# A change to a kernel

A Trainium2 kernel in raw Bass. Each change is traced through the code before it is run; then its result is given, and at the end why.

## The inputs

From the reference program:

~~~python
D_MODEL = 1024
BATCH = 1
SEQ = 2048
DEPTH = 1
D_MIX = D_MODEL
D_POOL = D_MIX // 2
POOL_WINDOWS = (2, 4, 8, 16)
N_POOL_GROUPS = len(POOL_WINDOWS)
POOL_GROUP = D_POOL // N_POOL_GROUPS
D_CONV = D_MIX - D_POOL
CONV_WIDTH = 3
D_PROJ = D_POOL + 3 * D_CONV
N_EXPERTS = 16
N_EXPERT_GROUPS = 4
EXPERTS_PER_GROUP = N_EXPERTS // N_EXPERT_GROUPS
TOP_K = 2
D_EXPERT = D_MODEL // 2
EXPERT_BLOCK = 128
ALPHA = float((2 * DEPTH) ** 0.25)
BETA = float((8 * DEPTH) ** -0.25)
LN_EPS = 1e-5
kernel_name = "hybrid_pool_conv_grouped_moe_deepnorm"
_drawn_inputs = setup_inputs
def setup_inputs(seed: int = 0) -> dict:
    key = jax.random.key(seed)
    ks = jax.random.split(key, 20)
    f32 = jnp.float32
    nrm = lambda k, shape: jax.random.normal(k, shape, f32)
    return {
        "x": nrm(ks[0], (BATCH, SEQ, D_MODEL)),
        "ln_in_g": 1.0 + 0.02 * nrm(ks[1], (D_MODEL,)),
        "ln_in_b": 0.02 * nrm(ks[2], (D_MODEL,)),
        "w_in": nrm(ks[3], (DEPTH, D_MODEL, D_PROJ)) * D_MODEL ** -0.5,
        "pool_w": nrm(ks[4], (DEPTH, N_POOL_GROUPS, POOL_GROUP, POOL_GROUP)) * POOL_GROUP ** -0.5,
        "pool_scale": 1.0 + 0.1 * nrm(ks[5], (DEPTH, D_POOL)),
        "conv_w": nrm(ks[6], (DEPTH, CONV_WIDTH, D_CONV)) * CONV_WIDTH ** -0.5,
        "conv_b": 0.02 * nrm(ks[7], (DEPTH, D_CONV)),
        "w_out": nrm(ks[8], (DEPTH, D_MIX, D_MODEL)) * (D_MIX ** -0.5 * BETA),
        "ln1_g": 1.0 + 0.02 * nrm(ks[9], (DEPTH, D_MODEL)),
        "ln1_b": 0.02 * nrm(ks[10], (DEPTH, D_MODEL)),
        "w_router": nrm(ks[11], (D_MODEL, N_EXPERTS)) * D_MODEL ** -0.5,
        "router_bias": 0.01 * nrm(ks[12], (N_EXPERTS,)),
        "exp_w1": nrm(ks[13], (DEPTH, N_EXPERTS, D_MODEL, D_EXPERT)) * D_MODEL ** -0.5,
        "exp_w3": nrm(ks[14], (DEPTH, N_EXPERTS, D_MODEL, D_EXPERT)) * D_MODEL ** -0.5,
        "exp_w2": nrm(ks[15], (DEPTH, N_EXPERTS, D_EXPERT, D_MODEL)) * (D_EXPERT ** -0.5 * BETA),
        "ln2_g": 1.0 + 0.02 * nrm(ks[16], (DEPTH, D_MODEL)),
        "ln2_b": 0.02 * nrm(ks[17], (DEPTH, D_MODEL)),
    }
def setup_inputs(seed=0):
    import zlib
    import numpy as np
    out = dict(_drawn_inputs(seed))
    spreads = {}
    factors = {}
    for name, (base, spread) in spreads.items():
        noise = np.random.default_rng([zlib.crc32(name.encode()), seed]).standard_normal(out[name].shape)
        drawn = base * np.exp(spread * noise) if base else spread * noise
        out[name] = __import__('jax').numpy.asarray(drawn.astype(out[name].dtype))
    for name, factor in factors.items():
        out[name] = (out[name] * factor).astype(out[name].dtype)
    return out
~~~

## The kernel

This version passes the check below. Parts that the changes do not touch are left out, as marked.

~~~python
from contextlib import ExitStack
import numpy as np
import concourse.bass as bass
import concourse.mybir as mybir
F32 = mybir.dt.float32
F32R = mybir.dt.float32r
F16 = mybir.dt.float16
I32 = mybir.dt.int32
U32 = mybir.dt.uint32
ACT = mybir.ActivationFunctionType
ALU = mybir.AluOpType
AX = mybir.AxisListType
P = 128
SEQ = 2048
D = 1024
KT = D // P
CHUNK = 512
NCH = SEQ // CHUNK
TPC = CHUNK // P
NT = SEQ // P
# ... lines 21 to 24 left out
NE = 16
NEG = 4
EPG = NE // NEG
DE = 512
FT = DE // P
# ... lines 30 to 37 left out
NB = 48
NBP = NB + 1
CAP = SEQ // P
COLS = NE * CAP
NONE = float(SEQ)
ROW = D + NE
ALIGN = 128
PHASE = 512
class Chain:
    def __init__(self, eng, sem):
        self.eng, self.sem, self.n = eng, sem, 0
    def mark(self, ins):
        ins.then_inc(self.sem, 1)
# ... lines 51 to 54 left out
    def link(self, ins):
        self.need(self.mark(ins))
def carry(eng, sem):
    eng.sem_inc(sem, 1)
def build(nc, x, ln_in_g, ln_in_b, w_in, pool_w, pool_scale, conv_w, conv_b, w_out, ln1_g, ln1_b,
          w_router, router_bias, exp_w1, exp_w3, exp_w2, ln2_g, ln2_b, out):
    h0_dram = nc.dram_tensor("h0_scratch", (SEQ, D), F32).ap()
    h1_dram = nc.dram_tensor("h1_scratch", (SEQ, ROW), F32).ap()
# ... lines 63 to 69 left out
    with ExitStack() as ctx:
        def sb(name, shape, dt=F32):
            return ctx.enter_context(nc.sbuf_tensor(name, shape, dt))
        def sem(name):
            return ctx.enter_context(nc.semaphore(name))
# ... lines 75 to 85 left out
        iota_c = sb("iota_c", [P, COLS], F16)
        upper = sb("upper", [P, P], F16)
        ones = sb("ones", [P, P], F16)
        lists = sb("lists", [P, 2, COLS], F16)
        seen = sb("seen", [P, NE], F16)
        ids = sb("ids", [P, NT])
# ... lines 92 to 147 left out
        class Routing:
            def __init__(self, c, work, keep, rows, cols):
# ... lines 150 to 165 left out
                self.mask = keep(n("mask"), te, F16)
# ... lines 167 to 174 left out
                self.col = keep(n("col"), [P, 2, TPC])
                self.row = keep(n("row"), [P, 2, TPC])
                self.hot_r = rows(n("hot_r"), [P, 2, TPC, P], F16)
                self.hot_c = cols(n("hot_c"), [P, 2, TPC, COLS], F16)
# ... lines 179 to 185 left out
        rt = [Routing(0, within("h1t", 4 * D), within("sum_b", ext), within("sum_a", ext), within("h1t", 4 * D)),
              Routing(1, within("h1t", 4 * D), within("sum_b", ext), within("sum_a", ext), within("h1t", 4 * D)),
              Routing(2, within("h1t", 4 * D), spare, spare, spare),
              Routing(3, last_r, last_r, last_r, last_r)]
        r = last_r
# ... lines 191 to 197 stand in the diff
        row_1 = r("row_1", [P, NE])
        cnt = r("cnt", [P, NE])
        nblk = r("nblk", [P, NE])
        end = r("end", [P, NE])
# ... lines 202 to 210 left out
        xt0_hi = e("xt0_hi", [P, KT, P], F32R)
        xt0_lo = e("xt0_lo", [P, KT, P], F32R)
        h1t_b = Place(ring_lo_end - 4 * 2 * UNIT, ring_lo_end)("h1t_b", [P, KT, P])
# ... lines 214 to 218 left out
        xt_hi = e("xt_hi", [P, KT, P], F32R)
        xt_lo = e("xt_lo", [P, KT, P], F32R)
        act_a = e("act_a", [P, DE])
        hid = e("hid", [P, DE])
        ht_hi = e("ht_hi", [P, FT, P], F32R)
        ht_lo = e("ht_lo", [P, FT, P], F32R)
        srow = e("srow", [P, D])
# ... lines 226 to 235 left out
        table = e("table", [P, 3, NBP], I32)
        gate = e("gate", [P, NBP])
        gat_now = e("gat_now", [P, 1], U32)
# ... lines 239 to 250 left out
        acc = [ctx.enter_context(nc.psum_tensor(f"acc{i}", [P, 512], F32)) for i in range(4)]
        aux = ctx.enter_context(nc.psum_tensor("aux", [P, 512], F32))
        tp = [ctx.enter_context(nc.psum_tensor(f"tp{i}", [P, 4, P], F32)) for i in range(2)]
        logits = ctx.enter_context(nc.psum_tensor("logits", [P, 512], F32))
# ... lines 255 to 305 left out
        s_dve = sem("dve_chain")
# ... lines 307 to 318 left out
        s_hot2 = sem("second_column_hots")
        s_lst2 = sem("second_column_done")
# ... lines 321 to 328 left out
        s_gn = sem("gather_index")
# ... lines 330 to 335 left out
        s_w2 = sem("w2_used")
        s_silu = sem("silu_done")
        s_hid = sem("hid_rows")
# ... lines 339 to 341 left out
        s_y = sem("y_rows")
# ... lines 343 to 349 left out
        s_plist = sem("columns_ready")
# ... lines 351 to 353 left out
        s_fst = sem("final_stats")
# ... lines 355 to 417 left out
        def _(pe):
            def three(dst, w_hi, w_lo, x_hi, x_lo, start, stop):
                nc.tensor.matmul(dst, w_hi, x_hi, start=start, stop=False)
                nc.tensor.matmul(dst, w_hi, x_lo, start=False, stop=False)
                return nc.tensor.matmul(dst, w_lo, x_hi, start=False, stop=stop)
            def unit_cols(slot, lo, n):
                return [a[:, slot, lo:lo + n] for a in (ring_hi, ring_lo)]
            def section(slot, which, bank, cols=slice(0, CHUNK), ks=range(KT)):
                for k in ks:
                    w = unit_cols(slot, (2 * k + which) * P, P)
                    mm = three(acc[bank][:, cols], *w, ht_v[0][:, k, cols], ht_v[1][:, k, cols], k == 0, k == KT - 1)
                return mm
            def first_units():
                for h in range(2):
                    pe.wait_ge(s_trlo, 4 * h + 4)
                    cols = slice(h * 2 * P, (h + 1) * 2 * P)
                    for j in range(2):
                        for which in range(2):
# ... lines 436 to 444 left out
                            mm = section(j, which, bank, cols, range(KT // 2, KT))
                            if h == 1:
                                mm.then_inc(s_sec[bank], 1)
                            elif bank == 2:
                                tr_tile(0, 2)
            def transpose_tile(rows, sem_out, banks=tp):
                for b in range(2):
                    for q in range(4):
                        k = 4 * b + q
                        mm = nc.tensor.transpose(banks[b][:, q, :], rows[:, k * P:(k + 1) * P], ident[:])
                    mm.then_inc(sem_out, 1)
            def tr_tile(c, t):
# ... lines 457 to 461 left out
                transpose_tile(hres[:, t, :] if isinstance(c, int) and c == 0 else hrow[:, t % 2, :], s_tr,
                               first_banks[t] if isinstance(c, int) and c == 0 else tp)
            def pool_map(c, g):
# ... lines 465 to 472 left out
                three(aux[:], pw_hi[:, g, :], pw_lo[:, g, :], mix_v[0][:, g, :], mix_v[1][:, g, :], True, True)\
# ... lines 474 to 479 left out
            def route_tile(c, t):
                pe.wait_ge(s_h1tc, (c * TPC + t + 1) * 2)
                tile = (c * TPC + t)
                dst = logits[:, bass.ds(tile * NE, NE)]
                for k in range(KT):
# ... lines 485 to 491 stand in the diff
                rm = rt[c].mask
                if c == 0:
                    pe.wait_ge(s_kset, N_SET)
                pe.wait_ge(s_mask, c + 1)
                if last:
                    pe.wait_ge(s_room, 1)
                nc.tensor.matmul(before.rearrange("p (t e) -> p t e", e=NE), ones[:],
                                 seen[:].unsqueeze(1).to_broadcast([P, TPC, NE]), start=True, stop=False)
                for t in range(1, TPC):
                    nc.tensor.matmul(before[:, t * NE:], ones[:], rm[:, 0:TPC - t, :].rearrange("p t e -> p (t e)"),
                                     start=False, stop=False)
                mm = nc.tensor.matmul(before, upper[:], rm[:].rearrange("p t e -> p (t e)"), start=False, stop=True)
                if last:
                    nc.tensor.matmul(counts, ones[:], seen[:], start=True, stop=False)
                    for t in range(TPC):
                        mm = nc.tensor.matmul(counts, ones[:], rm[:, t, :], start=False, stop=t == TPC - 1)
                mm.then_inc(s_pre, 1)
            def h1_ready(t):
                pe.wait_ge(s_h1, LAST * TPC + t + 1)
                if t == 1:
                    pe.wait_ge(s_res, NCH * 2 * TPC - TPC + 2)
                elif t >= 2:
                    pe.wait_ge(s_h1tc, (LAST * TPC + t - 1) * 2)
            def h1_last(t, k):
                mm = nc.tensor.transpose(last_banks[t % 2][k // 4][:, k % 4, :], hres[:, t, k * P:(k + 1) * P], ident[:])
                if k % 4 == 3:
                    mm.then_inc(s_h1t, 1)
            def route_last(t, k):
                if k % 4 == 0:
                    pe.wait_ge(s_h1tc, (LAST * TPC + t) * 2 + k // 4 + 1)
                tile = LAST * TPC + t
                mm = nc.tensor.matmul(logits[:, tile * NE:(tile + 1) * NE], (h1t, h1t_b)[t % 2][:, k, :], wr[:, k, :],
                                      start=(k == 0), stop=(k == KT - 1))
                if k == KT - 1:
                    mm.then_inc(s_log, 1)
            def first_count():
                pe.wait_ge(s_hot, 2 * LAST)
                pe.wait_ge(s_seen, LAST)
                nc.tensor.matmul(counts[:, 0:1], ones[:], seen[:, 0:1], start=True, stop=True).then_inc(s_cnt0, 1)
# ... lines 531 to 537 stand in the diff
                if c == LAST:
                    pe.wait_ge(s_xtlo, 2)
                for k in range(2):
                    pe.wait_ge(s_hot, 2 * c + k + 1)
                    for t in range(TPC):
                        mm = nc.tensor.matmul(aux[:, k * COLS:(k + 1) * COLS], rt[c].hot_r[:, k, t, :],
                                              rt[c].hot_c[:, k, t, :], start=t == 0, stop=t == TPC - 1)
                mm.then_inc(s_lst, 1)
            def chunk(c, first, last):
                if first:
                    first_units()
                for j in range(2 if first else 0, 8):
# ... lines 550 to 554 left out
                    for which in range(2):
                        sct = (j % 2) * 2 + which
                        if g == 0 and not first:
# ... lines 558 to 561 left out
                    if j == 0 and c >= 2:
                        list_tiles(c - 2)
# ... lines 564 to 570 left out
                def half(j, t, n, b):
                    for a in range(2):
                        for q in range(2):
                            k = 4 * a + 2 * b + q
                            w = [mix_v[i][:, k, t * P:(t + 1) * P] for i in range(2)]
                            xs = unit_cols(j % RING1, (2 * a + q) * 512, 512)
                            mm = three(acc[t][:], *w, *xs, b == 0 and a == 0 and q == 0, b == 1 and a == 1 and q == 1)
                    if b == 1:
                        mm.then_inc(s_out, 1)
                    return mm
                for j in range(8, 10 if last else CU):
# ... lines 582 to 589 left out
                    for t in range(TPC):
# ... lines 591 to 594 left out
                        mm = half(j, t, n, b)
# ... lines 596 to 601 left out
                    if b == 0:
                        mm.then_inc(s_used, 1)
# ... lines 604 to 630 left out
            def x_tile(b):
                pe.wait_ge(s_gat, b * 16 + 16)
                if not (isinstance(b, int) and b == 1):
                    pe.wait_ge(s_xtlo, b * 2)
                transpose_tile(xg[:, 0:D], s_xt)
# ... lines 636 to 645 left out
            def up(e_of, which, used):
                for h in range(2):
                    pe.wait_ge(s_elo[which], e_of * 2 + h + 1)
                    for q in range(4):
                        k = 4 * h + q
                        xs = unit_cols(2 * which + h, q * 512, 512)
                        mm = three(acc[which][:], xt_hi[:, k, :], xt_lo[:, k, :], *xs,
                                   k == 0, k == KT - 1)
                mm.then_inc(used, 1)
            def down_first(parts):
                for k, n in parts:
                    pe.wait_ge(s_elo[2], k // 2 + 1)
                    xs = unit_cols(4 + k // 2, k % 2 * 1024 + n * 512, 512)
                    mm = three(acc[2 + n][:], ht_hi[:, k, :], ht_lo[:, k, :], *xs, k == 0, k == FT - 1)
                return mm
            def down(e_of, between=None):
                for h in range(2):
                    if h == 1 and between is not None:
                        hid_tile(between)
                    pe.wait_ge(s_elo[2], e_of * 2 + h + 1)
                    for q in range(2):
                        k = 2 * h + q
                        for n in range(2):
                            xs = unit_cols(4 + h, q * 1024 + n * 512, 512)
                            mm = three(acc[2 + n][:], ht_hi[:, k, :], ht_lo[:, k, :], *xs,
                                       k == 0, k == FT - 1)
                mm.then_inc(s_w2, 1)
            def down_last():
                for h in range(2):
                    pe.wait_ge(s_elo[2], (NE - 1) * 2 + h + 1)
# ... lines 676 to 682 stand in the diff
                if not (isinstance(b, int) and b == 0):
                    pe.wait_ge(s_htlo, b)
                for q in range(FT):
                    mm = nc.tensor.transpose(bank[:, q, :], hid[:, q * P:(q + 1) * P], ident[:])
                mm.then_inc(s_htr, 1)
            for t in range(TPC):
                if t + 1 < TPC:
                    h1_ready(t + 1)
                for k in range(KT):
                    if t == TPC - 1 and k == KT // 2:
# ... lines 693 to 698 left out
                    pe.wait_ge(s_res, NCH * 2 * TPC)
                if t + 1 < TPC:
                    up_first(t)
            pe.sem_inc(s_w2, 1)
# ... lines 703 to 734 stand in the diff
                pe.wait_ge(s_silu, b)
                up(e_of, 0, s_w1)
                pe.wait_ge(s_hid, b)
                up(e_of, 1, s_w3)
                x_tile(b + 1)
                pe_of = pe.value_load(table[0:1, 0, bass.ds(b - 1, 1)], min_val=0, max_val=NE - 1)
                pe.wait_ge(s_htlo, b)
                pe.wait_ge(s_y, b)
                down(pe_of)
                hid_tile(b)
            pe_of = pe.value_load(table[0:1, 0, bass.ds(nb1 - 1, 1)], min_val=0, max_val=NE - 1)
            pe.wait_ge(s_xtlo, nb1 * 2 + 2)
            pe.wait_ge(s_silu, nb1)
            up(NE - 1, 0, s_w1)
            pe.wait_ge(s_hid, nb1)
            up(NE - 1, 1, s_w3)
# ... lines 751 to 758 stand in the diff
            def split_hi(slot_in, landed, slot):
                act.wait_ge(s_stage[slot_in], landed)
                nc.scalar.copy(ring_hi[:, slot:slot + 1, :], staged(slot_in)).then_inc(s_hi, 1)
            def split_hi_expert(ex, j):
                act.wait_ge(s_stage[j], (ex + 1) * 16 + (MU // 2 * 32 if j < 2 else 0))
                nc.scalar.copy(ring_hi[:, j:j + 1, :], staged(j)).then_inc(s_ehi[j // 2], 1)
            def unit_ahead(c, j, last):
                ja = j + RING1 - 1
                if ja >= CU and last:
# ... lines 768 to 792 left out
            def route_exp(c):
                act.wait_ge(s_ex, c + 1)
                nc.scalar.activation(rt[c].prob[:], rt[c].shift[:], ACT.Exp).then_inc(s_exd, 1)
            def h1t_copy(c, t):
                if c >= 1 and t == 0:
                    act.wait_ge(s_lst, c)
                for b in range(2):
                    act.wait_ge(s_h1t, (c * TPC + t) * 2 + b + 1)
                    nc.scalar.copy(h1t[:, 4 * b:4 * b + 4, :], tp[b][:]).then_inc(s_h1tc, 1)
            def alpha_h1(c, t):
# ... lines 803 to 806 left out
                act.dma_start(sum_dram[bass.ds((c * TPC + t) * P, P), :], hres[:, t, :]).then_inc(s_ahout[t], 16)
            def res_load(c, t):
                act.wait_ge(s_ahout[t], c * 16)
                act.wait_ge(s_h0out[t], c * 16)
                act.dma_start(hres[:, t, :], h0_dram[bass.ds((c * TPC + t) * P, P), :]).then_inc(s_hres[t], 16)
# ... lines 812 to 821 left out
            def chunk(c, first, last):
                for j in range(CU):
# ... lines 824 to 836 left out
                    if j < 8 and j % 2 == 0:
# ... lines 838 to 842 left out
                        nc.scalar.copy(zext[:, 2:], acc[1][:]).then_inc(s_free[1], 1)
                    if j < 8 and j % 2 == 1:
# ... lines 845 to 854 left out
                        nc.scalar.copy(vext[:, HIST:], acc[2][:]).then_inc(s_free[2], 1)
# ... lines 856 to 914 left out
            def x_hi(b):
                for h in range(2):
                    act.wait_ge(s_xt, b * 2 + h + 1)
                    nc.scalar.copy(xt_hi[:, 4 * h:4 * h + 4, :], tp[h][:]).then_inc(s_xthi, 1)
            def gate_col(b, e_of):
                act.wait_ge(s_gat, b * 16 + 16)
                nc.scalar.copy(gate[:, bass.ds(b, 1)], xg[:, bass.ds(e_of + D, 1)]).then_inc(s_gcol, 1)
# ... lines 922 to 925 left out
            def silu(b):
                act.wait_ge(s_w1, b + 1)
                if not (isinstance(b, int) and b == 0):
                    act.wait_ge(s_hid, b)
                bank = acc[3] if isinstance(b, int) and b == 0 else acc[0]
                nc.scalar.activation(act_a[:], bank[:], ACT.Silu).then_inc(s_silu, 1)
# ... lines 932 to 934 left out
                act.wait_ge(s_fm, n)
                nc.scalar.mul(arow[:], nrow[:], frstd[:]).then_inc(s_fn, 1)
            def units_hi(ex, w):
# ... lines 938 to 945 stand in the diff
                    hid_hi(b - 1)
                    silu(b)
                with act.If(ends > 0):
                    if first:
                        split_hi_expert(e_of + 1, 0)
                    else:
                        units_hi(e_of + 1, 0)
# ... lines 953 to 958 stand in the diff
                act.wait_ge(s_w3, b + 1)
                x_hi(b + 1)
                with act.If(ends > 0):
                    if first:
                        split_hi_expert(e_of + 1, 1)
                    units_hi(e_of + 1, 1)
                if not first:
                    act.wait_ge(s_w2, b + 1)
                    carry(act, s_act_past)
                    with act.If(ended > 0):
                        units_hi(e_of, 2)
# ... lines 970 to 978 left out
            nb = act.value_load(nblocks[0:1, 0:1], min_val=NE + 1, max_val=NB)
            nb1 = act.value_load(nblocks[0:1, 1:2], min_val=NE, max_val=NB - 1)
            with act.Fori(2, nb1) as b:
                turn(b, False)
            ended = act.value_load(table[0:1, 1, bass.ds(nb1 - 1, 1)], min_val=0, max_val=1)
# ... lines 984 to 987 left out
            act.wait_ge(s_htr, nb)
            nc.scalar.copy(xt_hi[:, 0:FT, :], aux[:].rearrange("p (k t) -> p k t", t=P)).then_inc(s_hthi, 1)
            act.wait_ge(s_w2, nb)
# ... lines 991 to 995 left out
        def _(dve):
# ... lines 997 to 1007 left out
            def norm_stats(rows, mv=mv, vareps=vareps):
# ... lines 1009 to 1012 left out
                V.tensor_scalar(vareps[:], mv[:, 1:2], EPS, None, ALU.add).then_inc(s_ve, 1)
            def norm_rows(n, rows, g, b, done, mv=mv, rstd=rstd):
# ... lines 1015 to 1018 left out
                V.scalar_tensor_tensor(out=rows, in0=rows, scalar=rstd[:], in1=b, op0=ALU.mult, op1=ALU.add).then_inc(done, 1)
            def ln_h(c, t, n):
                if isinstance(c, int) and c == 0:
                    rows = hres[:, t, :]
                    dve.wait_ge(s_x0[t], 16)
                else:
                    rows = hrow[:, t % 2, :]
# ... lines 1026 to 1028 left out
            def ln_h1(c, t, n):
                rows = hres[:, t, :]
# ... lines 1031 to 1033 left out
            def tr_lo(c, t):
                for b in range(2):
                    dve.wait_ge(s_trhi, (c * TPC + t) * 2 + b + 1)
                    cols = (slice(None), slice(4 * b, 4 * b + 4), slice(t * P, (t + 1) * P))
# ... lines 1038 to 1040 left out
            def z_rows(c, g):
# ... lines 1042 to 1044 left out
                V.tensor_tensor(zext[:, 2:], zext[:, 2:], acc[0][:], ALU.mult).then_inc(s_z, 1)
# ... lines 1046 to 1081 left out
            def gate_rows(c, g):
                dve.wait_ge(s_sec[3], c * NG + g + 1)
                V.tensor_tensor(cacc[:], cacc[:], acc[3][:], ALU.mult).then_inc(s_cv, 1)
# ... lines 1085 to 1093 left out
            def residual(c, n, t):
# ... lines 1095 to 1100 left out
                cols = hres[:, t, n * 512:(n + 1) * 512]
                V.scalar_tensor_tensor(out=cols, in0=cols, scalar=ALPHA, in1=acc[t][:], op0=ALU.mult,
                                       op1=ALU.add).then_inc(s_res, 1)
# ... lines 1104 to 1118 left out
            def route_wins(c):
# ... lines 1120 to 1136 left out
                ch.link(red(by_g(r.won), r.wins[:].rearrange("p q i j -> p q j i"), ALU.add))
                ch.link(V.tensor_tensor(r.lost[:], r.lost[:], r.won[:], ALU.subtract))
            def route_mask(c):
                r = rt[c]
                by_g = lambda a: a[:].rearrange("p t (g i) -> p (t g) i", i=EPG)
                ch.link(V.scalar_tensor_tensor(out=r.top[:], in0=r.lost[:], scalar=0.0, in1=r.sel[:], op0=ALU.is_lt,
                                               op1=ALU.mult))
                ch.link(red(r.score[:].rearrange("p t g -> p (t g)"), by_g(r.top), ALU.add))
                ch.link(V.tensor_tensor(r.gwins[:], r.score[:].unsqueeze(2).to_broadcast(G4),
                                        r.score[:].unsqueeze(3).to_broadcast(G4), ALU.is_gt))
                ch.link(V.scalar_tensor_tensor(out=r.gwins[:], in0=r.gwins[:], scalar=-0.5,
                                               in1=tri[:].unsqueeze(1).to_broadcast(G4), op0=ALU.add, op1=ALU.mult))
                red(r.glost[:], r.gwins[:], ALU.add)
                red(r.gwon[:], r.gwins[:].rearrange("p t g h -> p t h g"), ALU.add)
# ... lines 1151 to 1153 left out
                V.scalar_tensor_tensor(out=tgi(r.mask), in0=r.glost[:].unsqueeze(3).to_broadcast(G4), scalar=-1.0,
                                       in1=tgi(r.top), op0=ALU.is_lt, op1=ALU.mult).then_inc(s_mask, 1)
                dve.wait_ge(s_mask, c + 1)
                ch.link(V.tensor_tensor(r.prob[:], r.prob[:], r.mask[:], ALU.mult))
                ch.link(red(r.gden[:], r.prob[:], ALU.add))
                ch.link(V.reciprocal(r.gden[:], r.gden[:]))
                V.tensor_tensor(r.gates[:].rearrange("p t (i g) -> p t g i", g=NEG), tgi(r.prob),
                                r.gden[:].unsqueeze(2).unsqueeze(3).to_broadcast(G4), ALU.mult).then_inc(s_gates, 1)
# ... lines 1162 to 1171 stand in the diff
                ch.link(V.tensor_scalar(r.row_i[:], r.code_i[:], P - 1, None, ALU.bitwise_and))
# ... lines 1173 to 1192 stand in the diff
                if not last:
                    ch.link(red(r.inc[:], r.mask[:].rearrange("p t e -> p e t"), ALU.add))
                    ch.link(V.tensor_tensor(seen[:], seen[:], r.inc[:], ALU.add))
                    dve.sem_inc(s_seen, 1)
            def take_lists(c):
                dve.wait_ge(s_lst, c + 1)
                flat = lists[:].rearrange("p k c -> p (k c)")
                V.tensor_tensor(flat, flat, aux[:], ALU.add).then_inc(s_taken, 1)
            def first_index():
                dve.wait_ge(s_taken, NCH - 1)
                V.tensor_copy(gat_0[:], lists[:, 0, 0:1]).then_inc(s_gn, 1)
            def first_full():
                dve.wait_ge(s_cnt0, 1)
                ch.link(V.tensor_scalar(lack, logits[:, NT * NE + TPC * NE:NT * NE + TPC * NE + 1], -1.0 / P, 1.0,
                                        ALU.mult, ALU.add))
                V.scalar_tensor_tensor(out=seen[:, 0:1], in0=lack, scalar=0.0, in1=seen[:, 0:1], op0=ALU.max,
                                       op1=ALU.add).then_inc(s_room, 1)
            def chunk(c, first, last):
                n = [TPC if first else (c - 1) * 8 + 2 * TPC]
# ... lines 1212 to 1214 left out
                for j in range(CU):
# ... lines 1216 to 1238 left out
                    if j < 8 and j % 2 == 1:
# ... lines 1240 to 1244 left out
                        if g == 3 and first:
                            for gg, w in enumerate(WINDOWS):
                                ins = V.memset(edge[:, gg, :], 1.0 / w)
# ... lines 1248 to 1321 left out
            for g, w in enumerate(WINDOWS):
                ins = V.tensor_scalar(edge[:, g, :], edge[:, g, :], float(w), None, ALU.min)
# ... lines 1324 to 1329 left out
            def x_lo(b):
                for h in range(2):
                    dve.wait_ge(s_xthi, b * 2 + h + 1)
                    V.tensor_tensor(xt_lo[:, 4 * h:4 * h + 4, :], tp[h][:], xt_hi[:, 4 * h:4 * h + 4, :].bitcast(F32),
                                    ALU.subtract).then_inc(s_xtlo, 1)
            def hid_rows(b):
                dve.wait_ge(s_silu, b + 1)
                dve.wait_ge(s_w3, b + 1)
                if not (isinstance(b, int) and b == 0):
                    dve.wait_ge(s_htr, b)
                dve.wait_ge(s_gcol, b + 1)
                col = gate_0 if isinstance(b, int) and b == 0 else gate[:, bass.ds(b, 1)]
                V.scalar_tensor_tensor(out=hid[:], in0=act_a[:], scalar=col, in1=acc[1][:], op0=ALU.mult,
                                       op1=ALU.mult).then_inc(s_hid, 1)
            def hid_lo(b):
                dve.wait_ge(s_hthi, b + 1)
                bank = hid_0[:] if isinstance(b, int) and b == 0 else aux[:].rearrange("p (k t) -> p k t", t=P)
                V.tensor_tensor(ht_lo[:], bank, ht_hi[:].bitcast(F32),
                                ALU.subtract).then_inc(s_htlo, 1)
            first_expert_lo(2)
            first_expert_lo(3)
            route_shift(NCH - 1)
            route_wins(NCH - 1)
            route_mask(NCH - 1)
# ... lines 1354 to 1360 stand in the diff
            tt(cnt[:].rearrange("p (i g) -> p g i", g=NEG),
               logits[:, NT * NE + TPC * NE:NT * NE + (TPC + 1) * NE].rearrange("p (g i) -> p g i", i=EPG),
               iota_e[:].rearrange("p (g i) -> p g i", i=EPG), ALU.subtract)
            tt(over[:], cnt[:].unsqueeze(2).to_broadcast([P, NE, NE]),
               iota_k[:].unsqueeze(1).to_broadcast([P, NE, NE]), ALU.is_gt)
            ch.link(red(nblk[:], over[:], ALU.add))
            ch.link(V.tensor_scalar(nblk[:], nblk[:], 1.0, None, ALU.max))
            ch.link(V.tensor_scalar(nblk[:, 0:1], nblk[:, 0:1], 2.0, None, ALU.max))
            ch.link(V.tensor_scalar(more, nblk[:, 0:1], 2.0, None, ALU.is_gt))
# ... lines 1370 to 1376 stand in the diff
            ch.link(V.tensor_tensor_scan(end[:], row_1[:], nblk[:], 0.0, ALU.mult, ALU.add))
            B3 = [P, NBP + 1, NE]
            tt(tb_a[:], end[:].unsqueeze(1).to_broadcast(B3), iota_b[:].unsqueeze(2).to_broadcast(B3), ALU.is_le)
            ch.link(red(f_e[:], tb_a[:], ALU.add))
            ch.link(V.tensor_scalar(f_e[:], f_e[:], float(NE - 1), None, ALU.min))
            ch.mark(V.tensor_copy(table[:, 0, :], f_e[:, 0:NBP]))
            tt(f_next[:], f_e[:, 0:NBP], f_e[:, 1:], ALU.not_equal)
            ch.mark(V.tensor_copy(table[:, 1, :], f_next[:]))
            ch.mark(V.tensor_scalar(f_same[:], f_next[:], -1.0, 1.0, ALU.mult, ALU.add))
            ch.link(V.tensor_scalar(f_step[:], f_e[:, 1:], float(CAP), -1.0, ALU.mult, ALU.add))
            tt(f_step[:], f_step[:], f_next[:], ALU.mult)
            ch.link(V.tensor_scalar(f_step[:], f_step[:], 1.0, None, ALU.add))
            ch.link(V.tensor_tensor_scan(f_col[:], f_same[:], f_step[:], 0.0, ALU.mult, ALU.add))
            ch.mark(V.tensor_scalar(table[:, 2, 1:NBP], f_col[:, 0:NBP - 1], float(COLS - 1), None, ALU.min))
            ch.mark(V.memset(table[:, 2, 0:1], 0))
            ch.mark(V.tensor_copy(nblocks[:, 0:1], end[:, NE - 1:NE]))
            ch.mark(V.tensor_scalar(nblocks[:, 1:2], end[:, NE - 1:NE], -1.0, None, ALU.add))
            ch.link(V.tensor_scalar(nblocks[:, 2:3], end[:, NE - 1:NE], -2.0, None, ALU.add))
# ... lines 1395 to 1402 left out
            def final_sums(b):
# ... lines 1404 to 1408 left out
                dve.wait_ge(s_w2, b + 2)
                for n in range(2):
                    cols = slice(n * 512, (n + 1) * 512)
                    ins = V.tensor_tensor(rrow[:, cols], srow[:, cols], acc[2 + n][:], ALU.add)
                ins.then_inc(s_y, 1)
            def final_rows(b):
                at0 = isinstance(b, int) and b == 0
                dve.wait_ge(s_y, b + 2)
                carry(dve, s_dve_past)
                V.bn_stats(fstats[:, 0, :], rrow[:, 0:512])
                V.bn_stats(fstats[:, 1, :], rrow[:, 512:1024]).then_inc(s_fst, 1)
                dve.wait_ge(s_fst, b * 2 + 1)
                carry(dve, s_dve_past)
                V.bn_aggr(fmv[:], fstats[:].rearrange("p a b -> p (a b)")).then_inc(s_fst, 1)
                if not at0:
                    dve.wait_ge(s_fr, b)
                dve.wait_ge(s_fst, b * 2 + 2)
                V.tensor_scalar(fve[:], fmv[:, 1:2], EPS, None, ALU.add).then_inc(s_fve, 1)
# ... lines 1427 to 1430 left out
                V.scalar_tensor_tensor(out=nrow[:], in0=rrow[:], scalar=fmv[:, 0:1], in1=g_2[:],
                                       op0=ALU.subtract, op1=ALU.mult).then_inc(s_fm, 1)
            def final_last(b):
                dve.wait_ge(s_sgat, b * 16 + 16)
                dve.wait_ge(s_fm, b)
                for n in range(2):
                    if n == 0:
                        dve.wait_ge(s_y0, 1)
# ... lines 1439 to 1445 stand in the diff
                ins.then_inc(s_fst, 1)
                dve.wait_ge(s_fst, b * 2 + 3)
                carry(dve, s_dve_past)
                V.bn_aggr(fmv[:], fstats[:].rearrange("p a b -> p (a b)")).then_inc(s_fst, 1)
                dve.wait_ge(s_fr, b)
                dve.wait_ge(s_fst, b * 2 + 4)
                V.tensor_scalar(fve[:], fmv[:, 1:2], EPS, None, ALU.add).then_inc(s_fve, 1)
                dve.wait_ge(s_fn, b)
                V.scalar_tensor_tensor(out=nrow[:], in0=srow[:], scalar=fmv[:, 0:1], in1=g_2[:],
                                       op0=ALU.subtract, op1=ALU.mult).then_inc(s_fm, 1)
                dve.wait_ge(s_fr, b + 1)
                dve.wait_ge(s_fo, b + 1)
                dve.wait_ge(s_fm, b + 1)
# ... lines 1459 to 1465 stand in the diff
                    if split:
                        hid_lo(b - 1)
                with dve.If(ends > 0):
                    units_lo(e_of + 1, 0, (0,) if first else (0, 1))
                hid_rows(b)
                x_lo(b + 1)
                with dve.If(ends > 0):
                    if first:
                        units_lo(e_of + 1, 0, (1,))
                    units_lo(e_of + 1, 1)
                if first:
                    hid_lo(b)
                final_sums(b - 1)
                final_rows(b - 1)
                if not first:
                    with dve.If(ended > 0):
                        units_lo(e_of, 2)
            def turn_last(b, prev):
                ended = dve.value_load(table[0:1, 1, bass.ds(b - 1, 1)], min_val=0, max_val=1)
                hid_lo(b - 1)
                hid_rows(b)
                dve.wait_ge(s_hthi, b + 1)
                V.tensor_tensor(xt_lo[:, 0:FT, :], aux[:].rearrange("p (k t) -> p k t", t=P),
                                xt_hi[:, 0:FT, :].bitcast(F32), ALU.subtract).then_inc(s_htlo, 1)
# ... lines 1490 to 1502 left out
        def _(pool):
# ... lines 1504 to 1513 left out
            def route_consts():
# ... lines 1515 to 1522 left out
                G.tensor_copy(iota_c[:], raw_i[:]).then_inc(s_kset, 1)
# ... lines 1524 to 1528 left out
                G.memset(lists[:], NONE).then_inc(s_kset, 1)
                G.iota(ids[:], pattern=[[P, NT]], base=-SEQ, channel_multiplier=1,
                       allow_small_or_imprecise_dtypes=True).then_inc(s_kset, 1)
            def gates_out(c):
                pool.wait_ge(s_gates, c + 1)
                carry(pool, s_pool_past)
                rows = h1_dram[c * CHUNK:(c + 1) * CHUNK, D:ROW].rearrange("(t p) e -> p t e", p=P)
                pool.dma_start(rows, rt[c].gates[:]).then_inc(s_gout, 16)
# ... lines 1537 to 1596 left out
            pool.wait_ge(s_gn, 1)
# ... lines 1598 to 1611 left out
            G.memset(xg[:], 0.0).then_inc(s_zero, 1)
            gates_out(NCH - 1)
            def index_sums(b):
# ... lines 1615 to 1618 left out
                G.tensor_copy(sum_now[:], by_blk[:, bass.ds(b, 1), 0]).then_inc(s_sn, 1)
            def gather_sums(b):
                pool.wait_ge(s_sn, b + 1)
                pool.wait_ge(s_y, b + 1)
# ... lines 1623 to 1625 left out
                G.indirect_dma_start(srow[:], None, sum_dram, bass.IndirectOffsetOnAxis(ap=sum_now[:, 0:1], axis=0),
                                     bounds_check=SEQ - 1, oob_is_err=False).then_inc(s_sgat, 16)
            def index_put(b):
# ... lines 1629 to 1631 left out
                G.tensor_copy(put_now[:], by_blk[:, bass.ds(b, 1), 1]).then_inc(s_pn, 1)
            def put_sums(b):
                pool.wait_ge(s_pn, b + 1)
                pool.wait_ge(s_y, b + 2)
                carry(pool, s_pool_past)
                G.indirect_dma_start(sum_dram, bass.IndirectOffsetOnAxis(ap=put_now[:, 0:1], axis=0), rrow[:], None,
                                     bounds_check=SEQ - 1, oob_is_err=False).then_inc(s_put, 16)
# ... lines 1639 to 1651 stand in the diff
                G.indirect_dma_start(out_rows, bass.IndirectOffsetOnAxis(ap=out_now[:, 0:1], axis=0), orow[:], None,
                                     bounds_check=SEQ - 1, oob_is_err=False).then_inc(s_store, 16)
            def index_rows(b):
                col = pool.value_load(table[0:1, 2, bass.ds(b, 1)], min_val=0, max_val=COLS - 1)
                G.tensor_copy(by_blk[:, bass.ds(b, 1), :], by_col[:, bass.ds(col, 1), :]).then_inc(s_seq, 1)
                if not (isinstance(b, int) and b < 3):
                    pool.wait_ge(s_gat, b * 16)
                    carry(pool, s_pool_past)
                    G.tensor_copy(gat_now[:], by_col[:, bass.ds(col, 1), 0]).then_inc(s_gn, 1)
            def gather_rows(b):
# ... lines 1662 to 1664 left out
                pool.wait_ge(s_gn, b + 1)
                carry(pool, s_pool_past)
                index = gat_2 if isinstance(b, int) and b == 2 else gat_now
                G.indirect_dma_start(xg[:], None, h1_dram, bass.IndirectOffsetOnAxis(ap=index[:, 0:1], axis=0),
                                     bounds_check=SEQ - 1, oob_is_err=False).then_inc(s_gat, 16)
            def gather_last(b):
# ... lines 1671 to 1676 left out
                G.indirect_dma_start(xg[:, 0:D], None, sum_dram, bass.IndirectOffsetOnAxis(ap=sum_now[:, 0:1], axis=0),
                                     bounds_check=SEQ - 1, oob_is_err=False).then_inc(s_sgat, 16)
            def block_end(b, rows):
# ... lines 1680 to 1683 left out
                if rows:
                    index_rows(b + 3)
                if rows:
# ... lines 1687 to 1689 left out
                if not rows:
                    gather_last(b + 1)
                    G.tensor_copy(out_last[:], by_blk[:, bass.ds(b + 1, 1), 2]).then_inc(s_on, 1)
                put_sums(b)
# ... lines 1694 to 1702 stand in the diff
                G.indirect_dma_start(out_rows, bass.IndirectOffsetOnAxis(ap=out_last[:, 0:1], axis=0), arow[:], None,
                                     bounds_check=SEQ - 1, oob_is_err=False).then_inc(s_store, 16)
            pool.sem_inc(s_y, 1)
# ... lines 1706 to 1714 left out
            G.memset(srow[:], 0.0).then_inc(s_szero, 1)
            pool.wait_ge(s_plist, 1)
            pool.wait_ge(s_tab, 1)
            nb = pool.value_load(nblocks[0:1, 0:1], min_val=NE + 1, max_val=NB)
# ... lines 1719 to 1724 left out
            nb1 = pool.value_load(nblocks[0:1, 1:2], min_val=NE, max_val=NB - 1)
            nb2 = pool.value_load(nblocks[0:1, 2:3], min_val=NE - 1, max_val=NB - 2)
# ... lines 1727 to 1731 left out
            pool.wait_ge(s_gat, nb * 16 + 16)
            pool.wait_ge(s_put, nb1 * 16)
            pool.wait_ge(s_store, nb * 16)
# ... lines 1735 to 1749 left out
~~~

## The check

Each version is built for the chip and then run in the instruction-level simulator with its race detector on. The run must end, and the outputs must be finite and agree with the reference within bounds. A version can fail by a data race, a semaphore race, a deadlock, NaN or inf, wrong values, a read of memory that it has not written, or a refusal by the build. The simulator fills memory that was never written with NaN and refuses most reads of bytes that still belong to an earlier tile. The race detector takes semaphore waits and drains, with what follows from them, as order. Queue order serves between TensorE's matmuls and transposes, except in the row-tile case below; on another engine it does not order a compute instruction's write after an earlier compute instruction's read, whatever the distance. It also counts as data races, when nothing orders them, two engines on one PSUM bank and 32-partition quadrant, reads included; two matmuls from different row tiles of one tiling mode into one bank and quadrant; and two Pool instructions in which different Q7 cores both read or both write the same 16 partitions, the cores being counted from each operand's start partition. A wait on an engine's compute instruction covers its earlier compute instructions. Most reads of SBUF or PSUM bytes last written under another tensor's name are refused, padding included.

## Change 1, to the kernel above

~~~diff
--- before.py
+++ after.py
@@ -191,7 +191,9 @@
         lo_7 = Place(ring_lo_end - 4 * UNIT, ring_lo_end)
         xg = lo_7("xg", [P, ROW])
         whole = lo_7("whole", [P, 2 * COLS], F16)
+        hot_2 = lo_7("hot_2", [P, TPC, P], F16)
         col_2 = r("col_2", [P, TPC], F16)
+        row_2 = r("row_2", [P, TPC])
         iota_e = r("iota_e", [P, NE])
         iota_k = r("iota_k", [P, NE])
         iota_b = r("iota_b", [P, NBP + 1])
@@ -485,7 +487,6 @@
                     mm = nc.tensor.matmul(dst, h1t[:, k, :], wr[:, k, :], start=(k == 0), stop=(k == KT - 1))
                 mm.then_inc(s_log, 1)
             LAST = NCH - 1
-            second = logits[:, NT * NE + (TPC + 1) * NE:NT * NE + (TPC + 1) * NE + 1]
             before = logits[:, NT * NE:NT * NE + TPC * NE]
             counts = logits[:, NT * NE + TPC * NE:NT * NE + (TPC + 1) * NE]
             def ranks(c, last=False):
@@ -531,7 +532,7 @@
             def second_column():
                 pe.wait_ge(s_hot2, 1)
                 for t in range(TPC):
-                    mm = nc.tensor.matmul(second, rt[LAST].hot_r[:, 0, t, :], col_2[:, t:t + 1],
+                    mm = nc.tensor.matmul(tp[1][:, 0, 0:1], hot_2[:, t, :], col_2[:, t:t + 1],
                                           start=t == 0, stop=t == TPC - 1)
                 mm.then_inc(s_lst2, 1)
             def list_tiles(c):
@@ -676,7 +677,7 @@
                 for n in range(2):
                     for k in range(FT):
                         xs = unit_cols(4 + k // 2, (k % 2) * 1024 + n * 512, 512)
-                        mm = three(acc[2 + n][:], xt_hi[:, k, :], xt_lo[:, k, :], *xs, k == 0, k == FT - 1)
+                        mm = three(acc[n][:], xt_hi[:, k, :], xt_lo[:, k, :], *xs, k == 0, k == FT - 1)
                     mm.then_inc((s_y0, s_w2)[n], 1)
             def hid_tile(b, bank=aux[:].rearrange("p (q t) -> p q t", t=P)):
                 pe.wait_ge(s_hid, b + 1)
@@ -703,32 +704,32 @@
             for k in range(TPC, KT):
                 mm = up_first(k)
             mm.then_inc(s_w1, 1)
-            for k in range(3):
+            for k in range(5):
                 up_second(k)
             ranks(LAST, True)
-            for k in range(3, KT - 1):
+            for k in range(5, KT - 1):
                 up_second(k)
             second_column()
             up_second(KT - 1).then_inc(s_w3, 1)
             hid_tile(0, hid_0)
-            list_tiles(LAST)
             pe.wait_ge(s_htlo, 1)
             groups = [(k, n) for k in range(FT) for n in range(2)]
             pe.wait_ge(s_silu, 1)
             down_first(groups[:2])
             x_tile(1)
-            down_first(groups[2:4])
+            list_tiles(LAST)
+            down_first(groups[2:3])
             pe.wait_ge(s_xtlo, 4)
             pe.wait_ge(s_silu, 1)
             up(0, 0, s_w1)
             up(0, 1, s_w3)
-            x_tile(2)
-            down_first(groups[4:]).then_inc(s_w2, 1)
-            pe.wait_ge(s_plist, 1)
-            hid_tile(1)
             pe.wait_ge(s_tab, 1)
             nb = pe.value_load(nblocks[0:1, 0:1], min_val=NE + 1, max_val=NB)
             nb1 = pe.value_load(nblocks[0:1, 1:2], min_val=NE, max_val=NB - 1)
+            x_tile(2)
+            down_first(groups[3:]).then_inc(s_w2, 1)
+            pe.wait_ge(s_plist, 1)
+            hid_tile(1)
             with pe.Fori(2, nb1) as b:
                 e_of = pe.value_load(table[0:1, 0, bass.ds(b, 1)], min_val=0, max_val=NE - 1)
                 pe.wait_ge(s_xtlo, b * 2 + 2)
@@ -751,8 +752,9 @@
             pe.wait_ge(s_htlo, nb1)
             pe.wait_ge(s_y, nb1)
             down(pe_of, nb1)
+            pe.wait_ge(s_silu, nb)
+            pe.wait_ge(s_hid, nb)
             pe.wait_ge(s_htlo, nb)
-            pe.wait_ge(s_y, nb)
             down_last()
         @block.scalar
         def _(act):
@@ -938,8 +940,10 @@
                 for j in (2 * w, 2 * w + 1):
                     split_hi_expert(ex, j)
             def turn(b, first):
-                e_of = act.value_load(table[0:1, 0, bass.ds(b, 1)], min_val=0, max_val=NE - 1)
-                e_next = act.value_load(table[0:1, 0, bass.ds(b + 1, 1)], min_val=0, max_val=NE - 1)
+                e_of = 0
+                if not first:
+                    e_of = act.value_load(table[0:1, 0, bass.ds(b, 1)], min_val=0, max_val=NE - 1)
+                    e_next = act.value_load(table[0:1, 0, bass.ds(b + 1, 1)], min_val=0, max_val=NE - 1)
                 ends = act.value_load(table[0:1, 1, bass.ds(b, 1)], min_val=0, max_val=1)
                 if not first:
                     ended = act.value_load(table[0:1, 1, bass.ds(b - 1, 1)], min_val=0, max_val=1)
@@ -953,6 +957,7 @@
                 if not (isinstance(b, int) and b == 1):
                     final_scale(b - 1)
                 if first:
+                    e_next = act.value_load(table[0:1, 0, bass.ds(b + 1, 1)], min_val=0, max_val=NE - 1)
                     act.dma_start(g_2[:], bc(ln2_g[0])).then_inc(s_fg, 16)
                     act.dma_start(b_2[:], bc(ln2_b[0])).then_inc(s_fg, 16)
                 gate_col(b + 1, e_next)
@@ -1162,10 +1167,20 @@
             def route_hots(c, last=False):
                 r = rt[c]
                 before = logits[:, NT * NE:NT * NE + TPC * NE].rearrange("p (t e) -> p t e", e=NE)
+                if last:
+                    V.tensor_tensor(col_2[:], ids[:, c * TPC:(c + 1) * TPC], r.mask[:, :, 0], ALU.mult)
                 dve.wait_ge(s_pre, c + 1)
+                if last:
+                    ch.link(V.tensor_scalar(row_2[:], before[:, :, 0], float(-P), None, ALU.add))
+                    for t in range(TPC):
+                        ins = V.tensor_scalar(hot_2[:, t, :], iota_c[:, 0:P], row_2[:, t:t + 1], None, ALU.is_equal)
+                    ins.then_inc(s_hot2, 1)
                 ch.link(V.tensor_tensor(r.code_e[:], before, r.mask[:], ALU.mult))
                 red(r.code[:, 1, :], r.code_e[:], ALU.max)
                 ch.link(red(r.both[:], r.code_e[:], ALU.add))
+                if last:
+                    dve.wait_ge(s_lst2, 1)
+                    V.tensor_tensor(gat_now[:], tp[1][:, 0, 0:1], lists[:, 0, 1:2], ALU.add).then_inc(s_gn, 1)
                 ch.link(V.tensor_tensor(r.code[:, 0, :], r.both[:], r.code[:, 1, :], ALU.subtract))
                 ch.link(V.tensor_copy(r.code_i[:], r.code[:]))
                 ch.mark(V.tensor_scalar(r.col_i[:], r.code_i[:], 7, None, ALU.logical_shift_right))
@@ -1173,20 +1188,12 @@
                 ch.mark(V.tensor_copy(r.col[:], r.col_i[:]))
                 ch.link(V.tensor_copy(r.row[:], r.row_i[:]))
                 if last:
-                    V.scalar_tensor_tensor(out=col_2[:], in0=r.col[:, 0, :], scalar=1.0,
-                                           in1=ids[:, c * TPC:(c + 1) * TPC], op0=ALU.is_equal, op1=ALU.mult)
-                    for t in range(TPC):
-                        ins = V.tensor_scalar(r.hot_r[:, 0, t, :], iota_c[:, 0:P], r.row[:, 0, t:t + 1], None, ALU.is_equal)
-                    ins.then_inc(s_hot2, 1)
+                    hid_rows(0)
                 for k in range(2):
                     if last and k == 1:
-                        dve.wait_ge(s_lst2, 1)
-                        V.tensor_tensor(gat_now[:], logits[:, NT * NE + (TPC + 1) * NE:NT * NE + (TPC + 1) * NE + 1],
-                                        lists[:, 0, 1:2], ALU.add).then_inc(s_gn, 1)
-                        hid_rows(0)
+                        hid_lo(0)
                     for t in range(TPC):
-                        if not (last and k == 0):
-                            V.tensor_scalar(r.hot_r[:, k, t, :], iota_c[:, 0:P], r.row[:, k, t:t + 1], None, ALU.is_equal)
+                        V.tensor_scalar(r.hot_r[:, k, t, :], iota_c[:, 0:P], r.row[:, k, t:t + 1], None, ALU.is_equal)
                         ins = V.tensor_scalar(r.hot_c[:, k, t, :], iota_c[:], r.col[:, k, t:t + 1],
                                               ids[:, c * TPC + t:c * TPC + t + 1], ALU.is_equal, ALU.mult)
                     ins.then_inc(s_hot, 1)
@@ -1354,7 +1361,7 @@
             route_hots(NCH - 1, True)
             def tt(out, a, b, op):
                 ch.link(V.tensor_tensor(out, a, b, op))
-            hid_lo(0)
+            x_lo(1)
             dve.wait_ge(s_lst, NCH)
             tt(whole[:], lists[:].rearrange("p k c -> p (k c)"), aux[:], ALU.add)
             dve.wait_ge(s_tset, 2)
@@ -1370,7 +1377,6 @@
             tt(step_2, whole[:, 2:3], whole[:, CAP:CAP + 1], ALU.subtract)
             tt(step_2, step_2, more, ALU.mult)
             V.tensor_tensor(gat_2[:], step_2, whole[:, CAP:CAP + 1], ALU.add).then_inc(s_gn, 1)
-            x_lo(1)
             V.tensor_tensor(by_col[:, :, 0], whole[:, 0:COLS], whole[:, COLS:], ALU.min)
             V.tensor_copy(by_col[:, :, 1], whole[:, 0:COLS])
             V.tensor_copy(by_col[:, :, 2], whole[:, COLS:]).then_inc(s_plist, 1)
@@ -1439,7 +1445,7 @@
                     else:
                         dve.wait_ge(s_w2, b + 2)
                     cols = slice(n * 512, (n + 1) * 512)
-                    V.tensor_tensor(srow[:, cols], xg[:, cols], acc[2 + n][:], ALU.add).then_inc(s_fst, 1)
+                    V.tensor_tensor(srow[:, cols], xg[:, cols], acc[n][:], ALU.add).then_inc(s_fst, 1)
                     dve.wait_ge(s_fst, b * 2 + 1 + n)
                     carry(dve, s_dve_past)
                     ins = V.bn_stats(fstats[:, n, :], srow[:, cols])
@@ -1459,7 +1465,9 @@
                 V.scalar_tensor_tensor(out=arow[:], in0=nrow[:], scalar=frstd[:], in1=b_2[:],
                                        op0=ALU.mult, op1=ALU.add).then_inc(s_fo, 1)
             def turn(b, first, split=True):
-                e_of = dve.value_load(table[0:1, 0, bass.ds(b, 1)], min_val=0, max_val=NE - 1)
+                e_of = 0
+                if not first:
+                    e_of = dve.value_load(table[0:1, 0, bass.ds(b, 1)], min_val=0, max_val=NE - 1)
                 ends = dve.value_load(table[0:1, 1, bass.ds(b, 1)], min_val=0, max_val=1)
                 if not first:
                     ended = dve.value_load(table[0:1, 1, bass.ds(b - 1, 1)], min_val=0, max_val=1)
@@ -1639,13 +1647,15 @@
             def final_root(b):
                 pool.wait_ge(s_fve, b + 1)
                 G.tensor_tensor(frstd[:], fve[:], half[:], ALU.pow).then_inc(s_fr, 1)
-            def final_put(b, n_on):
+            def final_put(b, n_on, rows):
                 if not (isinstance(b, int) and b == 0):
                     pool.wait_ge(s_store, b * 16)
                 carry(pool, s_pool_past)
                 G.tensor_copy(out_now[:], by_blk[:, bass.ds(b, 1), 2]).then_inc(s_on, 1)
                 pool.wait_ge(s_fn, b + 1)
                 G.tensor_tensor(orow[:], arow[:], b_2[:], ALU.add).then_inc(s_fo, 1)
+                if not rows:
+                    final_root(b + 1)
                 pool.wait_ge(s_on, n_on)
                 pool.wait_ge(s_fo, b + 2)
                 carry(pool, s_pool_past)
@@ -1694,9 +1704,8 @@
                 final_root(b)
                 if rows:
                     gather_sums(b + 1)
-                final_put(b, b + 1 if rows else b + 2)
+                final_put(b, b + 1 if rows else b + 2, rows)
             def last_end(b):
-                final_root(b)
                 pool.wait_ge(s_on, b + 1)
                 pool.wait_ge(s_fo, b + 2)
                 carry(pool, s_pool_past)
~~~

### Trace

1. Inventory by hunk.
- Allocation: `hot_2` [P,4,128] F16 is new in `lo_7`; `row_2` [P,4] is new in `r`.
- PE: the `second` column in `logits` goes. `second_column` now reads `hot_2` and writes `tp[1][:, 0, 0:1]`.
- `down_last` moves from `acc[2+n]` to `acc[n]`.
- PE order: `ranks(LAST, True)` follows five `up_second`. `list_tiles(LAST)` follows `x_tile(1)`. The `down_first` groups are split 2/1/5. The `s_tab` wait moves before `x_tile(2)`.
- PE tail: `s_y >= nb` goes; `s_silu >= nb` and `s_hid >= nb` come.
- ACT and DVE `turn`: `e_of = 0` when first; ACT loads `e_next` later.
- DVE `route_hots`: `col_2` and `gat_now` move early, `row_2` and `hot_2` are new; `hid_rows(0)` moves before the loop and `hid_lo(0)` moves in; `x_lo(1)` moves before the `s_lst` wait.
- `final_last` reads `acc[n]`.
- Pool: `final_root(b + 1)` moves into `final_put` when `rows` is false.

2. Space in `lo_7`. A unit is 2048 fp32 columns (`q * 1024 + n * 512`), so the place holds 8192 bytes. `xg` takes 1040*4 = 4160, `whole` 1024 and `hot_2` 4*128*2 = 1024, which makes 6208. It fits. `h1t_b` starts one unit lower and takes 4096 bytes, so it ends before slot 7. Can PE still be reading slot 7 when `hot_2` is written? The write follows `dve.wait_ge(s_pre, c + 1)`, incremented by `ranks`, and a wait on PE covers its earlier matmuls. `row_2` takes 16 bytes of `r`, whose total is left out.

3. Is the new index the same number? Formerly `col_2` was id where the smaller code has column 1, and the row was `code & 127`. Expert 0 has the lowest code range, so column 1 means `before[:, :, 0]` in 128..255. The new `row_2 = before - 128` lies in 0..127 exactly then. Outside it, `is_equal` with `iota_c[:, 0:P]` finds nothing. Tokens not of expert 0 have `r.mask[:, :, 0]` = 0, so `col_2` is 0. The ids of chunk 3 are -512..-1, exact in F16. Index 0 is expert 0 under both the (g i) and (i g) orders. The filler from `first_full` is in `seen` before `ranks`, through `s_room`. The value agrees.

4. Ordering of those operands. `mask` is complete at `dve.wait_ge(s_mask, c + 1)` in `route_mask`, before `col_2` reads it. `row_2` is linked before the `hot_2` loop. `ins.then_inc(s_hot2, 1)` sits on the last `hot_2` write and covers `col_2`. PE waits `s_hot2` 1. All four planes of `hot_2` are written in full. `col_2` is now written before the `s_pre` wait; which bytes `last_r` shares is left out, so an earlier reader there cannot be checked.

5. Does anybody hold `tp[1]` when `second_column` writes it? The last earlier readers are the `h1t` copies. `route_last` waits `s_h1tc` for the copies. The eight `up_first` steps precede and need the whole of block 0's transposed rows; the exact wait is left out. The next reader is DVE's `gat_now` add, after `s_lst2`. The next writer is `x_tile(1)`, on `s_gat >= 32`. That gather waits `s_gn >= 2`, the increment on the `gat_now` add. If `hid_0` shared that bank, `hid_tile(0, hid_0)` waits `s_hid` 1, which follows the add in DVE's stream. The add has one PSUM input, so it is legal.

6. Deadlock over the new order? DVE: `s_pre` 4, `hot_2`, `s_lst2`, `gat_now`, `hid_rows(0)` (`s_silu` 1, `s_w3` 1), hots k=0, `hid_lo(0)` (`s_hthi` 1), hots k=1, `x_lo(1)`, `s_lst` 4. PE: `ranks`, `second_column`, `s_w3`, `hid_tile(0)`, `s_htlo` 1, `x_tile(1)`, `list_tiles(LAST)` (`s_hot` 7 and 8). Each PE wait is met by DVE work standing before DVE's next wait on later PE work. `x_lo(1)` needs ACT's `x_hi(1)`, which was already needed before the tables were made, so ACT issues it before its table loads. No cycle appears.

7. Does `s_tab` before `x_tile(2)` close a ring? The tables need `s_lst` 4, `s_tset` and DVE's own chain; PE's lists and both `up(0, ...)` are issued earlier. The printed table lines wait on neither `s_w2` 2 nor `s_htr` 2. Lines 1395 to 1402 are left out.

8. `x_tile(1)` now precedes `list_tiles(LAST)`, so ACT may fill `xt_hi`, and DVE `xt_lo`, while PE reads `rt[3].hot_r` and `hot_c`. Do places `e` and `last_r` share bytes? Both definitions are left out. `aux` itself is guarded: DVE reads it before `s_plist`, and `hid_tile(1)` waits for that.

9. `down_first`: groups (0,0),(0,1) | (1,0) | (1,1)..(3,1). The start is at k=0 and the stop at k=3, per bank. Bank 3 is free after `s_silu` 1, since `silu(0)` reads `acc[3]`; bank 2 likely is by then too. `up(0, 0)` and `up(0, 1)` write banks 0 and 1; `acc[1]` was read before `s_hid` 1.

10. `down_last`, with N=20: nb=20, nb1=19. `silu(19)` raises `s_silu` to 20 after reading `acc[0]`; `hid_rows(19)` raises `s_hid` to 20 after reading `acc[1]`. PE waits for both. `final_sums(18)` may still read `acc[2]` and `acc[3]`, now other banks, so the removed `s_y` wait guarded nothing that is still touched. `final_last` reads `acc[0]` after `s_y0` while PE writes `acc[1]`, and `acc[1]` after `s_w2` 21.

11. `turn(1, True)`: expert 0 has at least two blocks (`nblk[:, 0:1]` max 2.0), so `e_of = 0` is right. `e_next` is loaded before `gate_col(b + 1, e_next)`.

12. Pool, last trip b=18. `final_root(19)` waits `s_fve` 20. Up to its `s_fve` increment, DVE's `final_last(19)` needs `s_sgat` 320 (`gather_last(19)`, issued earlier), `s_fr` 19 (`final_root(18)`, earlier), and PE and ACT work only. Does it overwrite `frstd` under ACT? `pool.wait_ge(s_fn, b + 1)` stands before it. Can DVE's `s_fo` increment satisfy Pool's `s_fo >= 20` early? DVE waits `s_fo, b + 1` = 20 first, after `orow` is made. `last_end` drops its root, so the count stays right.

13. Weighing. No printed line gives a fault. The riskiest new access is the write of `tp[1][:, 0, 0:1]` and its DVE read, closed by `s_lst2` and then by `s_gn` to `s_gat` before `x_tile(1)`. What remains is possible sharing of bytes between `e` and `last_r`, which would be a race. The forecast is a pass.

Verdict before the run: it passes the check (chance of passing: 77 in 100).

### Result

The version passed the check.

## Why change 1 passed

A near version failed with a data race:

~~~text
PsumBankConflict: PSUM bank conflict (core 0): PE WRITE(logits) and the earlier DVE READ(logits) both use PSUM bank 7, partitions 0-31, and nothing orders them: the earlier instruction is DVE instruction #776 and engine PE is only synchronized with DVE instructions through #775.
Prior Instruction I-6748 : DVE TensorTensor out=[dt.float32@code_e_3_170_set:[[64, 128], [1, 64]]] in=[dt.float32@logits_set+256:[[512, 128], [1, 64]], dt.float16@mask_3_168_set:[[64, 128], [1, 64]]] op=AluOpType.mult  update:S[dve_chain]++1
[cut]
~~~

From that version to this one:

~~~diff
--- before.py
+++ after.py
@@ -488,5 +488,4 @@
                 mm.then_inc(s_log, 1)
             LAST = NCH - 1
-            second = logits[:, NT * NE + (TPC + 1) * NE:NT * NE + (TPC + 1) * NE + 1]
             before = logits[:, NT * NE:NT * NE + TPC * NE]
             counts = logits[:, NT * NE + TPC * NE:NT * NE + (TPC + 1) * NE]
@@ -534,5 +533,5 @@
                 pe.wait_ge(s_hot2, 1)
                 for t in range(TPC):
-                    mm = nc.tensor.matmul(second, hot_2[:, t, :], col_2[:, t:t + 1],
+                    mm = nc.tensor.matmul(tp[1][:, 0, 0:1], hot_2[:, t, :], col_2[:, t:t + 1],
                                           start=t == 0, stop=t == TPC - 1)
                 mm.then_inc(s_lst2, 1)
@@ -1182,6 +1181,5 @@
                 if last:
                     dve.wait_ge(s_lst2, 1)
-                    V.tensor_tensor(gat_now[:], logits[:, NT * NE + (TPC + 1) * NE:NT * NE + (TPC + 1) * NE + 1],
-                                    lists[:, 0, 1:2], ALU.add).then_inc(s_gn, 1)
+                    V.tensor_tensor(gat_now[:], tp[1][:, 0, 0:1], lists[:, 0, 1:2], ALU.add).then_inc(s_gn, 1)
                 ch.link(V.tensor_tensor(r.code[:, 0, :], r.both[:], r.code[:, 1, :], ALU.subtract))
                 ch.link(V.tensor_copy(r.code_i[:], r.code[:]))
~~~

The change raises `s_hot2` early: right after the `hot_2` loop, which needs only `row_2[:] = before[:, :, 0] - P`. DVE then goes on to `V.tensor_tensor(r.code_e[:], before, r.mask[:], ALU.mult)`, a second read of `logits`. PE's `second_column` waits only for `pe.wait_ge(s_hot2, 1)`, so its matmuls may run beside that read.

The line that keeps this right is the new target, `nc.tensor.matmul(tp[1][:, 0, 0:1], hot_2[:, t, :], ...)`, with `gat_now` read from the same place after `s_lst2`.

The near version kept `second`, a column of `logits`. Its message names exactly this pair: PE WRITE(logits) against DVE READ(logits), PSUM bank 7, partitions 0-31, with PE synchronized only through DVE #775; the prior instruction I-6748 writes `code_e_3_170_set`. Distinct columns did not help. The rule is in the check and in the Trainium skill's PSUM page: bank and quadrant count, reads included.

In the kernel before the change, `second` also lay in `logits`. There `s_hot2` was raised after the `code_e` read and the linked steps down to `r.row`, so the wait covered that read.

In the printed lines the next transposes into `tp[1]` are those of `x_tile(1)` (the bank of `hid_0` is left out, and `hid_tile(0, hid_0)` waits for `s_hid` 1, raised after the `gat_now` add). `x_tile(1)` waits for `s_gat` 32, likely the gather released by `s_gn` from the `gat_now` add.

On a chip. No chip run of this version is shown, and a pass in the simulator leaves that open.

The trace in hindsight. The forecast was right. Step 5 decided it: it follows `tp[1]` from its earlier readers to `x_tile(1)` through `s_lst2`, `s_gn` and `s_gat`. It closes the new bank but never says why the old one had become unsafe, the `code_e` read of `logits` after `s_hot2`; step 13 omits it too.

Step 5's "eight `up_first` steps" rests on left-out lines: the printed calls make three plus four, seven. Its account of block 0's transposes, step 4's bytes of `last_r`, step 7's unseen table lines and step 8's sharing of `e` with `last_r` were also open. The pass settles these for the simulator's check only.

To carry over. When a semaphore increment is moved ahead of later reads by the same engine, list those reads by PSUM bank and quadrant, and check that the engine released by it does not write there, even in other columns, unless another wait orders the two.
